# Software pipelining of the prompt-attention and sample-attention steps, with the score half of each step issued ahead of the value half of the step before

A Trainium2 kernel in Tile, reviewed for correctness before it was run.

## The reference

~~~python
import math
import jax, jax.numpy as jnp
from jax import lax
import numpy as np
D_MODEL = 2048
BATCH = 1
SEQ = 512
DEPTH = 1
DEC_BATCH = 8
DEC_SEQ = 8
PAST_LEN = 512
PAGE_SIZE = 128
N_HEADS = 8
N_KV_HEADS = 2
HEAD_DIM = 128
GROUP = N_HEADS // N_KV_HEADS
D_ATTN = N_HEADS * HEAD_DIM
D_KV = N_KV_HEADS * HEAD_DIM
IDX_HEADS = 8
IDX_DIM = 64
TOPK_MAX = 256
Q_BLOCK = 128
N_BUCKETS = 32
MAX_DISTANCE = 128
D_CONV = D_MODEL // 2
CONV_WIDTH = 31
EPS = 1e-6
NEG = -1e30
SPLITS = (('q', D_ATTN), ('k', D_KV), ('v', D_KV), ('z_attn', D_ATTN),
          ('q_idx', IDX_HEADS * IDX_DIM), ('k_idx', IDX_DIM), ('w_idx', IDX_HEADS),
          ('glu_val', D_CONV), ('glu_gate', D_CONV), ('z_conv', D_CONV),
          ('gate_attn', D_MODEL), ('gate_conv', D_MODEL))
D_IN = sum(w for _, w in SPLITS)
kernel_name = 'dsa_conformer_gated_hybrid_step'
def rms_norm(x, g):
    xf = x.astype(jnp.float32)
    y = xf * lax.rsqrt(jnp.mean(xf * xf, axis=-1, keepdims=True) + EPS)
    return y.astype(x.dtype) * g
def layer_norm(x, g, b):
    xf = x.astype(jnp.float32)
    mu = jnp.mean(xf, axis=-1, keepdims=True)
    var = jnp.mean(jnp.square(xf - mu), axis=-1, keepdims=True)
    return ((xf - mu) * lax.rsqrt(var + EPS)).astype(x.dtype) * g + b
def t5_bucket(dist):
    n = jnp.maximum(dist, 0)
    max_exact = N_BUCKETS // 2
    ratio = jnp.log(jnp.maximum(n, 1).astype(jnp.float32) / max_exact) / math.log(MAX_DISTANCE / max_exact)
    large = jnp.minimum(max_exact + (ratio * (N_BUCKETS - max_exact)).astype(jnp.int32), N_BUCKETS - 1)
    return jnp.where(n < max_exact, n, large)
def split_columns(h):
    out = {}
    off = 0
    for name, w in SPLITS:
        out[name] = h[..., off:off + w]
        off += w
    return out
def dsa_block(q, q_idx, w_idx, q_pos, k, v, k_idx, rel_bias, top_k):
    f32 = jnp.float32
    B, Tq = q.shape[0], q.shape[1]
    L = k.shape[1]
    dots = jnp.einsum('bthd,bsd->bths', q_idx.astype(f32), k_idx.astype(f32)) * (IDX_DIM ** -0.5)
    score = jnp.einsum('bths,bth->bts', jax.nn.relu(dots), w_idx.astype(f32)) * (IDX_HEADS ** -0.5)
    causal = jnp.arange(L, dtype=jnp.int32)[None, :] <= q_pos[:, None]
    score = jnp.where(causal[None], score, -jnp.inf)
    _, sel = lax.top_k(score, top_k)
    valid = sel <= q_pos[None, :, None]
    gather = jax.vmap(lambda arr, idx: arr[idx])
    k_sel = gather(k, sel)
    v_sel = gather(v, sel)
    qg = q.reshape(B, Tq, N_KV_HEADS, GROUP, HEAD_DIM)
    logits = jnp.einsum('btkgd,btjkd->btkgj', qg.astype(f32), k_sel.astype(f32)) * (HEAD_DIM ** -0.5)
    bias = rel_bias.astype(f32)[t5_bucket(q_pos[None, :, None] - sel)]
    bias = bias.reshape(B, Tq, top_k, N_KV_HEADS, GROUP).transpose(0, 1, 3, 4, 2)
    logits = jnp.where(valid[:, :, None, None, :], logits + bias, NEG)
    probs = jax.nn.softmax(logits, axis=-1)
    out = jnp.einsum('btkgj,btjkd->btkgd', probs.astype(v.dtype), v_sel)
    return out.reshape(B, Tq, D_ATTN).astype(q.dtype)
def decoder_layer(x, k_past, v_past, kidx_past, conv_past, ln_g, w_in, conv_w, conv_b,
                  conv_norm_g, conv_norm_b, w_pw, b_pw, w_up_attn, w_up_conv, w_out, rel_bias):
    B, T, _ = x.shape
    P = k_past.shape[1]
    L = P + T
    top_k = min(TOPK_MAX, L // 4)
    c = split_columns(rms_norm(x, ln_g) @ w_in)
    q = c['q'].reshape(B, T, N_HEADS, HEAD_DIM)
    k_new = c['k'].reshape(B, T, N_KV_HEADS, HEAD_DIM)
    v_new = c['v'].reshape(B, T, N_KV_HEADS, HEAD_DIM)
    kidx_new = c['k_idx']
    q_idx = c['q_idx'].reshape(B, T, IDX_HEADS, IDX_DIM)
    w_idx = c['w_idx']
    k_all = jnp.concatenate([k_past, k_new], axis=1)
    v_all = jnp.concatenate([v_past, v_new], axis=1)
    kidx_all = jnp.concatenate([kidx_past, kidx_new], axis=1)
    qb = min(Q_BLOCK, T)
    if T % qb:
        qb = T
    nb = T // qb
    def to_blocks(a):
        return a.reshape(B, nb, qb, *a.shape[2:]).swapaxes(0, 1)
    q_pos = (P + jnp.arange(T, dtype=jnp.int32)).reshape(nb, qb)
    def attend(blk):
        qb_, qi_, wi_, pos_ = blk
        return dsa_block(qb_, qi_, wi_, pos_, k_all, v_all, kidx_all, rel_bias, top_k)
    attn = lax.map(attend, (to_blocks(q), to_blocks(q_idx), to_blocks(w_idx), q_pos))
    attn = attn.swapaxes(0, 1).reshape(B, T, D_ATTN)
    branch_attn = (attn * jax.nn.silu(c['z_attn'])) @ w_up_attn
    u = c['glu_val'] * jax.nn.sigmoid(c['glu_gate'])
    u_pad = jnp.concatenate([conv_past, u], axis=1)
    dw = lax.conv_general_dilated(u_pad, conv_w[:, None, :], window_strides=(1,), padding='VALID',
                                  dimension_numbers=('NWC', 'WIO', 'NWC'),
                                  feature_group_count=D_CONV) + conv_b
    conv_out = jax.nn.silu(layer_norm(dw, conv_norm_g, conv_norm_b)) @ w_pw + b_pw
    branch_conv = (conv_out * jax.nn.silu(c['z_conv'])) @ w_up_conv
    merged = jax.nn.sigmoid(c['gate_attn']) * branch_attn + jax.nn.sigmoid(c['gate_conv']) * branch_conv
    y = x + merged @ w_out
    return y, k_new, v_new, kidx_new, u_pad[:, -(CONV_WIDTH - 1):]
def setup_inputs(seed: int = 0) -> dict:
    key = jax.random.key(seed)
    ks = jax.random.split(key, 24)
    n_pages = PAST_LEN // PAGE_SIZE
    n_used = DEC_BATCH * n_pages
    n_phys = n_used + max(1, n_used // 4)
    nrm = jax.random.normal
    f32 = jnp.float32
    page_table = jax.random.permutation(ks[0], n_phys)[:n_used].astype(jnp.int32).reshape(DEC_BATCH, n_pages)
    return {
        'x_prompt': nrm(ks[1], (BATCH, SEQ, D_MODEL), f32),
        'x_sample': nrm(ks[2], (DEC_BATCH, DEC_SEQ, D_MODEL), f32),
        'cache_k': nrm(ks[3], (DEPTH, n_phys, PAGE_SIZE, N_KV_HEADS, HEAD_DIM), f32),
        'cache_v': nrm(ks[4], (DEPTH, n_phys, PAGE_SIZE, N_KV_HEADS, HEAD_DIM), f32),
        'cache_kidx': nrm(ks[5], (DEPTH, n_phys, PAGE_SIZE, IDX_DIM), f32),
        'state_conv': 0.5 * nrm(ks[6], (DEPTH, DEC_BATCH, CONV_WIDTH - 1, D_CONV), f32),
        'page_table': page_table,
        'ln_g': 1.0 + 0.02 * nrm(ks[7], (DEPTH, D_MODEL), f32),
        'w_in': nrm(ks[8], (DEPTH, D_MODEL, D_IN), f32) * D_MODEL ** -0.5,
        'conv_w': nrm(ks[9], (DEPTH, CONV_WIDTH, D_CONV), f32) * CONV_WIDTH ** -0.5,
        'conv_b': 0.02 * nrm(ks[10], (DEPTH, D_CONV), f32),
        'conv_norm_g': 1.0 + 0.02 * nrm(ks[11], (DEPTH, D_CONV), f32),
        'conv_norm_b': 0.02 * nrm(ks[12], (DEPTH, D_CONV), f32),
        'w_pw': nrm(ks[13], (DEPTH, D_CONV, D_CONV), f32) * D_CONV ** -0.5,
        'b_pw': 0.02 * nrm(ks[14], (DEPTH, D_CONV), f32),
        'w_up_attn': nrm(ks[15], (DEPTH, D_ATTN, D_MODEL), f32) * D_ATTN ** -0.5,
        'w_up_conv': nrm(ks[16], (DEPTH, D_CONV, D_MODEL), f32) * D_CONV ** -0.5,
        'w_out': nrm(ks[17], (DEPTH, D_MODEL, D_MODEL), f32) * D_MODEL ** -0.5,
        'rel_bias': 0.5 * nrm(ks[18], (N_BUCKETS, N_HEADS), f32),
        'final_g': 1.0 + 0.02 * nrm(ks[19], (D_MODEL,), f32),
    }
def reference(x_prompt, x_sample, cache_k, cache_v, cache_kidx, state_conv, page_table,
              ln_g, w_in, conv_w, conv_b, conv_norm_g, conv_norm_b, w_pw, b_pw,
              w_up_attn, w_up_conv, w_out, rel_bias, final_g):
    def gather_pages(pool):
        g = pool[page_table]
        return g.reshape(g.shape[0], g.shape[1] * g.shape[2], *g.shape[3:])
    B = x_prompt.shape[0]
    dt = x_prompt.dtype
    xp, xs = x_prompt, x_sample
    kp_l, vp_l, ip_l, cp_l = [], [], [], []
    ks_l, vs_l, is_l, cs_l = [], [], [], []
    for layer in range(DEPTH):
        params = (ln_g[layer], w_in[layer], conv_w[layer], conv_b[layer], conv_norm_g[layer],
                  conv_norm_b[layer], w_pw[layer], b_pw[layer], w_up_attn[layer],
                  w_up_conv[layer], w_out[layer], rel_bias)
        xp, kp, vp, ip, cp = decoder_layer(
            xp,
            jnp.zeros((B, 0, N_KV_HEADS, HEAD_DIM), dt),
            jnp.zeros((B, 0, N_KV_HEADS, HEAD_DIM), dt),
            jnp.zeros((B, 0, IDX_DIM), dt),
            jnp.zeros((B, CONV_WIDTH - 1, D_CONV), dt),
            *params)
        xs, ks_, vs_, is_, cs_ = decoder_layer(
            xs,
            gather_pages(cache_k[layer]),
            gather_pages(cache_v[layer]),
            gather_pages(cache_kidx[layer]),
            state_conv[layer],
            *params)
        kp_l.append(kp); vp_l.append(vp); ip_l.append(ip); cp_l.append(cp)
        ks_l.append(ks_); vs_l.append(vs_); is_l.append(is_); cs_l.append(cs_)
    y_prompt = rms_norm(xp, final_g)
    y_sample = rms_norm(xs, final_g)
    return (y_prompt, y_sample,
            jnp.stack(kp_l), jnp.stack(vp_l), jnp.stack(ip_l), jnp.stack(cp_l),
            jnp.stack(ks_l), jnp.stack(vs_l), jnp.stack(is_l), jnp.stack(cs_l))
_first_inputs = setup_inputs
def setup_inputs(seed=0):
    import zlib
    import numpy as np
    out = dict(_first_inputs(seed))
    spreads = {}
    factors = {'conv_b': 7.649,
     'conv_norm_g': 25.733,
     'conv_norm_b': 26.047,
     'b_pw': 8.0,
     'final_g': 8.464,
     'cache_k': 3.078,
     'cache_kidx': 2.764,
     'rel_bias': 4.879}
    for name, (base, spread) in spreads.items():
        noise = np.random.default_rng([zlib.crc32(name.encode()), seed]).standard_normal(out[name].shape)
        drawn = base * np.exp(spread * noise) if base else spread * noise
        out[name] = __import__('jax').numpy.asarray(drawn.astype(out[name].dtype))
    for name, factor in factors.items():
        out[name] = (out[name] * factor).astype(out[name].dtype)
    return out
_narrow_inputs = setup_inputs
def setup_inputs(seed=0):
    out = dict(_narrow_inputs(seed))
    wider = {'conv_norm_g': 3.24, 'conv_norm_b': 3.23, 'b_pw': 7.45, 'final_g': 3.27}
    for name, times in wider.items():
        mean = out[name].mean()
        out[name] = (mean + times * (out[name] - mean)).astype(out[name].dtype)
    return out
_drawn_inputs = setup_inputs
def setup_inputs(seed=0):
    import zlib
    import numpy as np
    out = dict(_drawn_inputs(seed))
    spreads = {}
    factors = {}
    for name, (base, spread) in spreads.items():
        noise = np.random.default_rng([zlib.crc32(name.encode()), seed]).standard_normal(out[name].shape)
        drawn = base * np.exp(spread * noise) if base else spread * noise
        out[name] = __import__('jax').numpy.asarray(drawn.astype(out[name].dtype))
    for name, factor in factors.items():
        out[name] = (out[name] * factor).astype(out[name].dtype)
    return out
~~~

## The kernel before

This version passed the check below.

Parts that the change does not touch are left out, as marked.

~~~python
import math
from contextlib import ExitStack, contextmanager, nullcontext
import numpy as np
import concourse.bass as bass
import concourse.tile as tile
from concourse import mybir
F32 = mybir.dt.float32
R = mybir.dt.float32r
BF = mybir.dt.bfloat16
I32 = mybir.dt.int32
AF = mybir.ActivationFunctionType
OP = mybir.AluOpType
AX = mybir.AxisListType
PSUM = bass.MemoryType.PSUM
DRAM = bass.MemoryType.DRAM
D = 2048
SEQ = 512
NB = 8
TS = 8
T = SEQ + NB * TS
HS = (slice(0, 256), slice(256, T))
T2 = T // 2
TS2 = (slice(0, T2), slice(T2, T))
HN = (256, T - 256)
NH = 8
PAST = 512
D_IN = 10312
C_Q, C_K, C_V, C_Z, C_QI, C_KI = 0, 1024, 1280, 1536, 2560, 3072
C_GV, C_GG, C_ZC, C_GA, C_GC = 3144, 4168, 5192, 6216, 8264
CW = 31
EPS = 1e-6
FMAX = float(np.finfo(np.float32).max)
LOW = -3.0e38
NEG = -1e30
BL = 648
NWARM = 20
CO = {}
def _consts():
    n = 0
    parts = []
    def add(name, a):
# ... lines 42 to 45 left out
        n += a.shape[1]
        parts.append(f)
    add("ident", np.eye(128))
    r = np.arange(128)
# ... lines 50 to 65 left out
    add("hsum", m.reshape(128, 256))
    dist = np.maximum(519 - np.arange(BL), 0)
    large = 16 + (np.log(np.maximum(dist, 1) / 16.0) / math.log(8.0) * 16).astype(np.int64)
    bucket = np.where(dist < 16, dist, np.minimum(large, 31))
    add("bucket", (np.arange(32)[:, None] == bucket[None, :]).astype(np.float32))
    return np.concatenate(parts, 1)
CONSTS = _consts()
def build(tc, I, O):
# ... lines 74 to 86 left out
    def ap(h, off, dims):
        return bass.AP(tensor=h.tensor, offset=h.offset + off, ap=[list(d) for d in dims])
    per = ctx.enter_context(tc.tile_pool(name="per", bufs=1))
    ps = ctx.enter_context(tc.tile_pool(name="ps", bufs=1, space=PSUM))
    dr = ctx.enter_context(tc.tile_pool(name="dr", bufs=1, space=DRAM))
    def pw(name="pw"):
        return ps.tile([128, 512], F32, name=name, tag="w", bufs=3)
    def po(name="po"):
        return ps.tile([128, 512], F32, name=name, tag="o", bufs=1)
    def st(name="st"):
        return per.tile([128, T], F32, name=name, tag="st", bufs=3)
    zs_d = dr.tile([NH, 128, T], F32, name="zs_d")
    q_d = dr.tile([NH, 128, T], F32, name="q_d")
    dw_d = dr.tile([8, 128, T], F32, name="dw_d")
    s_d = dr.tile([8, 128, T], F32, name="s_d")
    a_d = dr.tile([NH, 128, T], F32, name="a_d")
    zc_d = dr.tile([8, 128, T], F32, name="zc_d")
    ga_d = dr.tile([16, 128, T], F32, name="ga_d")
    gc_d = dr.tile([16, 128, T], F32, name="gc_d")
    row_d = dr.tile([8, BL], F32, name="row_d")
    bias_d = dr.tile([8, 128 * BL], F32, name="bias_d")
    ncc = CONSTS.shape[1]
    cst = per.tile([128, CO["expand"][0]], F32, name="cst")
    def C(name, p=128):
        a, b = CO[name]
        return cst[:p, a:b]
    ident = C("ident")
    def weight_unit(w, width, c0, n, kt0, lvl=0):
        with pri(lvl) if lvl is not None else nullcontext():
            raw = per.tile([128, 8, 128], F32, name="wraw", tag="wraw", bufs=3)
            dma(raw[:, :, :n], ap(w, kt0 * 128 * width + c0, [[width, 128], [128 * width, 8], [1, n]]))
            return split(raw, n)
    def split(raw, n=128):
        k = raw.shape[1]
        hi = per.tile([128, 8, 128], R, name="whi", tag="whi", bufs=3)[:, :k, :n]
        s.copy(hi, raw[:, :, :n])
        lo = per.tile([128, 8, 128], R, name="wlo", tag="wlo", bufs=2)[:, :k, :n]
        v.tensor_sub(lo, raw[:, :, :n], hi.bitcast(F32))
        return hi, lo
    def strassen(pool, w, width, ca, cb, A, ev, kts=16, lvl=6, EV=1):
        n = kts // 2
        with pri(0):
            raws = []
            for c0, half, tag in ((ca, 0, "wx"), (cb, 0, "wraw"), (cb, 1, "wraw"), (ca, 1, "wx")):
                t = (per.tile([128, 8, 128], F32, name="wraw", tag="wraw", bufs=3) if tag == "wraw" else
                     pool.tile([128, 8, 128], F32, name="wx", tag="wx", bufs=2))[:, :n]
                dma(t, ap(w, half * n * 128 * width + c0, [[width, 128], [128 * width, n], [1, 128]]))
                raws.append(t)
            b11, b12, b22, b21 = raws
            t2 = pool.tile([128, 8, 128], F32, name="t2", tag="wt", bufs=2)[:, :n]
            t3 = pool.tile([128, 8, 128], F32, name="t3", tag="wt", bufs=2)[:, :n]
        def bank():
            return ps.tile([128, 512], F32, name="mms", tag="mm", bufs=4)[:, :T2]
        def product(raw, x):
            p = ps.tile([128, 512], F32, name="mms", tag="mm", bufs=4)[:, :T2]
            with pri(0):
                hi, lo = split(raw)
            with pri(lvl):
                for k in range(n):
                    for j, (a, part) in enumerate(((hi, 0), (hi, 1), (lo, 0))):
                        pe.matmul(p, a[:, k], A[x](part, k), start=(k == 0 and j == 0), stop=(k == n - 1 and j == 2))
            return p
        def kept():
            return pool.tile([128, T2], F32, name="sk", tag="sk", bufs=6)
# ... lines 151 to 187 left out
    def block(w, width, c0, x, n=128, kts=16, lvl=6, hs=(0, 1), units=None):
        p = {h: ps.tile([128, 512], F32, name=f"mm{h}", tag="mm", bufs=4) for h in hs}
        for u in range(kts // 8):
            hi, lo = units[u] if units else weight_unit(w, width, c0, n, u * 8)
            with pri(lvl):
                for k in range(8):
                    kt = u * 8 + k
                    for j, (a, part) in enumerate(((hi, 0), (hi, 1), (lo, 0))):
                        for h in hs:
                            pe.matmul(p[h][:n, :HN[h]], a[:, k, :n], x(part, kt, h),
                                      start=(kt == 0 and j == 0), stop=(kt == kts - 1 and j == 2))
        return p
    def halves(p):
        return [(p[h][:, :HN[h]], HS[h]) for h in range(2)]
    def rsqrt(pool, var, shape, tag, tiles=None, last=True):
        if tiles:
            r, t = tiles
        else:
            r = pool.tile(shape, F32, name="rs_r", tag=tag + "r", bufs=2)
            t = pool.tile(shape, F32, name="rs_t", tag=tag + "t", bufs=2)
# ... lines 208 to 212 left out
        if not last:
            return r, t
        v.tensor_mul(r, r, t)
        return r
    X = [per.tile([128, 2, 8, T], R, name=f"x{i}", tag=f"x{i}") for i in range(2)]
    xk = lambda part, kt: X[kt // 8][:, part, kt % 8]
    cp = per.tile([128, 8, 36], F32, name="cp")
    idx = per.tile([128, 8], I32, name="idx")
    TILES = [(i * 128, 128) for i in range(4)] + [(512, 64)]
    def xrows(i):
        return (ap(I["x_prompt"], i * 128 * D, [[D, 128], [1, D]]) if i < 4
                else ap(I["x_sample"], 0, [[D, 64], [1, D]]))
    with tc.tile_pool(name="p0", bufs=1) as p0, pri(-1):
        one = p0.tile([128, 1], F32, name="one")
        v.memset(one, 1.0)
        s.activation(one, one, AF.Sqrt)
        ptr = p0.tile([128, 32], I32, name="ptr")
        ptf = p0.tile([128, 8], F32, name="ptf")
        xt = [p0.tile([128, D], F32, name=f"xt{i}") for i in range(5)]
        ss = p0.tile([128, 5, 3], F32, name="ss")
        g.memset(ss, 0.0)
        glin = p0.tile([16, 128], F32, name="glin")
        gcol = p0.tile([128, 16], F32, name="gcol")
        def load(i):
            for cs in (slice(0, D // 2), slice(D // 2, D)):
                dma(xt[i][:TILES[i][1], cs], xrows(i)[:, cs])
        wz = p0.tile([128, 512], BF, name="wz")
        v.memset(wz, 0.0)
        pz = ps.tile([128, 512], F32, name="pz", tag="o", bufs=1)
        for _ in range(NWARM):
            pe.matmul(pz, wz[:, :128], wz, start=True, stop=True)
        load(0)
        dma(cst[:, :128], ap(I["consts"], 0, [[ncc, 128], [1, 128]]))
        dma(glin, ap(I["ln_g"], 0, [[128, 16], [1, 128]]))
        load(1)
        dma(ptr, ap(I["page_table"], 0, [[0, 128], [1, 32]]))
        units = [weight_unit(I["w_in"], D_IN, C_KI, 72, u, lvl=None) for u in (0, 8)]
        for i in (2, 3, 4):
            load(i)
        dma(cst[:, 128:], ap(I["consts"], 128, [[ncc, 128], [1, CO["expand"][0] - 128]]))
        pt = ps.tile([128, 512], F32, name="pt", tag="w", bufs=3)
        pe.transpose(pt[:, :16], glin, ident[:16, :16])
        v.tensor_copy(gcol, pt[:, :16])
        PT_TAGS = (("mm", "w"), ("w", "w", "w", "o"))
        SQ = [[("A", 0, 1024), ("D", 1024, 2048)], [("A", 0, 1024), ("A", 1024, 1536), ("D", 1536, 2048)]] + \
             [[("A", 0, 1024), ("D", 1024, 2048)]] * 2 + [[("A", 0, 1024), ("A", 1024, 1536), ("D", 1536, 2048)]]
        SCALE = [(0, 1, "D"), (1, 3, "P"), (3, 4, "D"), (4, 8, "P"), (8, 12, "P"), (12, 16, "P")]
        junk = p0.tile([128, 2, D // 2], BF, name="junk")
        for h, tiles in enumerate(((0, 1), (2, 3, 4))):
# ... lines 262 to 271 left out
            var, rt, rr = (p0.tile([128, 3], F32, name=nm, tag=nm, bufs=2)[:, :m] for nm in ("var", "rt", "rr"))
# ... lines 273 to 286 left out
            for kt in range(16):
                tag = PT_TAGS[h][kt % len(PT_TAGS[h])]
                pt = ps.tile([128, 512], F32, name="pt", tag=tag, bufs={"mm": 4, "w": 3, "o": 1}[tag])
# ... lines 290 to 302 left out
        v.tensor_copy(idx, ptf)
    xin = lambda part, kt, h: xk(part, kt)[:, HS[h]]
    win = lambda c0, n=128, lvl=6: block(I["w_in"], D_IN, c0, xin, n, 16, lvl)
    p1c = tc.tile_pool(name="p1", bufs=1)
    p1 = p1c.__enter__()
    pAc = tc.tile_pool(name="pA", bufs=1)
    pA = pAc.__enter__()
    CH, TK, EV = 3, 5, 1
    with pri(CH):
        cs2 = p1.tile([128, 512], F32, name="cs2", tag="L", bufs=2)
        dma(cs2[:64], ap(I["consts"], CO["expand"][0], [[ncc, 64], [1, 512]]))
        expand = p1.tile([64, 512], BF, name="expand")
        v.tensor_copy(expand, cs2[:64])
        hsum = p1.tile([128, 4, 64], F32, name="hsum", tag="PT", bufs=2)
        dma(hsum, ap(I["consts"], CO["hsum"][0], [[ncc, 128], [64, 4], [1, 64]]))
        onehot = p1.tile([32, BL], F32, name="onehot", tag="A")
        dma(onehot, ap(I["consts"], CO["bucket"][0], [[ncc, 32], [1, BL]]))
        rb = p1.tile([32, 8], F32, name="rb")
        dma(rb, I["rel_bias"])
        brow = p1.tile([8, BL], F32, name="brow", tag="ktok")
# ... lines 323 to 326 left out
        dma(row_d, brow)
        dma(ap(bias_d, 0, [[BL, 128], [128 * BL, 8], [1, BL]]), ap(row_d, 0, [[0, 128], [BL, 8], [1, BL]]))
        bias_s = p1.tile([128, 520], F32, name="bias_s")
        for b2 in range(2):
            dma(bias_s[b2 * 64:(b2 + 1) * 64], ap(bias_d, 7, [[128 * BL, 8], [BL - 1, 8], [1, 520]]))
    def gather(out, cache, width, b):
        src = ap(cache, 0, [[width, 40 * 32], [1, width]])
        return g.indirect_dma_start(out=out, out_offset=None, in_=src,
                                    in_offset=bass.IndirectOffsetOnAxis(ap=idx[:, b:b + 1], axis=0))
    p = block(I["w_in"], D_IN, C_KI, xin, 72, units=units)
    kwQ = p1.tile([128, T + 512], F32, name="kwQ", tag="kcT", bufs=2)
    kwT = kwQ[:72, :T]
    QB = kwQ[:, T:].rearrange("p (j c) -> p j c", j=4)
    kst = p1.tile([128, SEQ], R, name="kst", tag="kcT", bufs=2)
    KN = p1.tile([128, 4, 8], F32, name="KN")
    kwt = p1.tile([128, 5, 72], F32, name="kwt")
    wsc = p1.tile([128, 4, 8], F32, name="wsc")
    wcol = p1.tile([128, 4], F32, name="wcol")
    wsel = p1.tile([128, 4, 64], F32, name="wsel", tag="aTs")
    SC = 0.125 / math.sqrt(8.0)
# ... lines 347 to 349 left out
    with pri(CH):
# ... lines 351 to 364 left out
        wt = p1.tile([128, 4, 8], F32, name="wt", tag="PN")
# ... lines 366 to 372 left out
    NW, NQ = SEQ - 128, T - 128
    qa = pA.tile([128, 2, 6, NW], R, name="qa")
    qb = p1.tile([128, 2, 2, NW], R, name="qb", tag="A")
    qdup = lambda part, h: qa[:, part, h] if h < 6 else qb[:, part, h - 6]
    qi = p1.tile([128, 4, 64], F32, name="qi", tag="qsm")
    for c in range(4):
        p = ps.tile([128, 512], F32, name="mm1", tag="mm", bufs=4)
# ... lines 380 to 406 left out
    with pri(CH):
        sc[4] = p1.tile([64, 6 + 520], F32, name="sc4")
        acc = po()
        accn = pw()
        for j in range(4):
            kic = p1.tile([128, 2, 256], F32, name="kic", tag="zt", bufs=2)
            for e in range(2):
                gather(kic[:, e, :], I["cache_kidx"], 256, 2 * j + e)
            kip = p1.tile([128, 4, 2, 64], F32, name="kip", tag="bt", bufs=2)
# ... lines 416 to 419 left out
            kt_ = p1.tile([128, 512], F32, name="kicT", tag="PT", bufs=2)
# ... lines 421 to 423 left out
            rl = p1.tile([128, 520], F32, name="rl", tag="L", bufs=2)
# ... lines 425 to 433 left out
    def scores(i):
        W = 128 * (i + 1)
        t = p1.tile([128, W], F32, name=f"sc{i}")
        sc[i] = t
        with pri(CH):
            for h in range(8):
# ... lines 440 to 443 left out
                rl = p1.tile([128, 520], F32, name="rl", tag="L", bufs=2)
# ... lines 445 to 451 left out
    def select(i, rounds):
        t = sc[i]
        n = t.shape[0]
        with pri(TK):
            for _ in range(rounds):
                m8 = p1.tile([128, 8], F32, name="m8", tag="m8", bufs=2)
# ... lines 458 to 465 left out
    am = p1.tile([64, T], BF, name="am")
    with pri(TK):
        v.tensor_scalar(am[:, :512], sc[4][:, 6:518], -FMAX, NEG, op0=OP.not_equal, op1=OP.mult)
        t8 = p1.tile([64, 8], F32, name="t8")
# ... lines 470 to 473 left out
    kh = p1.tile([128, 2, SEQ], R, name="kh")
    kl = p1.tile([128, 2, SEQ], R, name="kl")
    kTs = p1.tile([128, 2, 64], F32, name="kTs")
    vt = p1.tile([128, 5, 256], F32, name="vt")
# ... lines 478 to 486 left out
    ktok = p1.tile([128, 5, 256], F32, name="ktok", tag="ktok")
# ... lines 488 to 510 left out
    pBc = tc.tile_pool(name="pB", bufs=1)
    pB = pBc.__enter__()
    for h in range(NH):
        p = win(C_Q + 128 * h)
        qT = st("qT")
        with pri(EV):
            for src, sl in halves(p):
                s.copy(qT[:, sl], src)
            dma(q_d[h], qT)
    qsm = p1.tile([128, 8, 8, 8], F32, name="qsm", tag="qsm")
    with pri(CH):
        qss = p1.tile([128, NH, 64], F32, name="qss", tag="zt", bufs=2)
        dma(qss, ap(q_d, 512, [[T, 128], [128 * T, NH], [1, 64]]))
        v.tensor_copy(qsm.rearrange("p b h t -> p h b t"), qss.rearrange("p h (b t) -> p h b t", b=8))
    def silu_store(c0, dst):
# ... lines 526 to 528 left out
            for src, sl in halves(p):
                s.activation(z[:, sl], src, AF.Sigmoid)
            for src, sl in halves(p):
                v.tensor_mul(z[:, sl], z[:, sl], src)
            dma(dst, z)
    def gate_store(c0, dst):
        p = win(c0)
        z = st("gt")
        with pri(EV):
            for src, sl in halves(p):
                s.activation(z[:, sl], src, AF.Sigmoid)
            dma(dst, z)
    with pri(CH):
        cpar = p1.tile([35, 1024], F32, name="cpar", tag="kcT", bufs=2)
        dma(cpar[:31], ap(I["conv_w"], 0, [[1024, 31], [1, 1024]]))
        for r, nm in enumerate(("conv_b", "conv_norm_g", "conv_norm_b", "b_pw")):
            dma(cpar[31 + r:32 + r], ap(I[nm], 0, [[1024, 1], [1, 1024]]))
        for q in range(2):
            pt = pw()
            for c in range(4):
                pe.transpose(pt[:, c * 36:c * 36 + 35], cpar[:, (q * 4 + c) * 128:(q * 4 + c + 1) * 128],
                             ident[:35, :35])
            s.copy(cp[:, q * 4:q * 4 + 4, :35], pt[:, :144].rearrange("p (c x) -> p c x", c=4)[:, :, :35])
        dma(ap(O["conv_sample"], 0, [[30 * 1024, 8], [1, 22 * 1024]]),
            ap(I["state_conv"], 8 * 1024, [[30 * 1024, 8], [1, 22 * 1024]]))
    def conv_tile(c):
        pg = win(C_GG + 128 * c)
        sg = st("sg")
        with pri(EV):
            for src, sl in halves(pg):
                s.activation(sg[:, sl], src, AF.Sigmoid)
        pv = win(C_GV + 128 * c)
        u = pB.tile([128, 30 + SEQ + 8 * 38], F32, name="u", tag="u", bufs=2)
        up = u[:, :30 + SEQ]
        us = u[:, 30 + SEQ:].rearrange("p (b w) -> p b w", b=8)
        with pri(EV):
            v.memset(up[:, :30], 0.0)
            v.tensor_mul(up[:, 30:286], pv[0][:, :256], sg[:, :256])
            v.tensor_mul(up[:, 286:], pv[1][:, :256], sg[:, 256:SEQ])
            v.tensor_mul(us[:, :, 30:], pv[1][:, 256:320].rearrange("p (b t) -> p b t", b=8),
                         sg[:, SEQ:].rearrange("p (b t) -> p b t", b=8))
        with pri(CH):
            stt = p1.tile([120, 2, 128], F32, name="stt", tag="stt", bufs=2)
            dma(stt, ap(I["state_conv"], c * 128, [[1024, 120], [120 * 1024, 2], [1, 128]]))
            pt = pw()
            for q in range(2):
                pe.transpose(pt[:, q * 120:(q + 1) * 120], stt[:, q], ident[:120, :120])
            s.copy(us[:, :, :30], pt[:, :240].rearrange("p (b w) -> p b w", b=8))
            tail = p1.tile([128, 94], F32, name="tail", tag="tail")
            v.tensor_copy(tail[:, :30], up[:, SEQ:])
            v.tensor_copy(tail[:, 30:].rearrange("p (b t) -> p b t", b=8), us[:, :, 30:])
            pt = pw()
            pe.transpose(pt[:94, :128], tail, ident)
            utok = p1.tile([94, 128], F32, name="utok", tag="utok")
            s.copy(utok, pt[:94, :128])
            dma(ap(O["conv_prompt"], c * 128, [[1024, 30], [1, 128]]), utok[:30])
            for b in range(8):
                dma(ap(O["conv_sample"], (b * 30 + 22) * 1024 + c * 128, [[1024, 8], [1, 128]]),
                    utok[30 + 8 * b:38 + 8 * b])
        with pri(TK):
            dw = pB.tile([128, T], F32, name="dw", tag="dw", bufs=2)
            o1 = dw[:, :SEQ]
            o2 = dw[:, SEQ:]
            for w in range(CW):
                k1 = cp[:, c, w:w + 1]
                a1 = up[:, w:w + SEQ]
                if w == 0:
                    v.tensor_scalar(o1, a1, k1, cp[:, c, 31:32], op0=OP.mult, op1=OP.add)
                else:
                    v.scalar_tensor_tensor(o1, a1, k1, o1, op0=OP.mult, op1=OP.add)
            for b in (0, 4):
                x = us[:, b:b + 4, :8]
                x = bass.AP(tensor=x.tensor, offset=x.offset, ap=[list(x.ap[0]), [38, 4], [1, 8], [1, CW]])
                tp = pB.tile([128, 4, 8, CW], F32, name="tp", tag="tp")
                v.tensor_tensor(tp, x, cp[:, c, None, None, :CW].to_broadcast([128, 4, 8, CW]), op=OP.mult)
                v.tensor_reduce(o2[:, b * 8:b * 8 + 32].rearrange("p (b t) -> p b t", b=4), tp, AX.X, OP.add)
            v.tensor_scalar(o2, o2, cp[:, c, 31:32], None, op0=OP.add)
            dma(dw_d[c], dw)
    SCALE = 128 ** -0.5
    def softmax(Lt, W, mx):
        nm = p1.tile([128, 1], F32, name="nm", tag="nm", bufs=4)
        v.tensor_scalar(nm, mx, -1.0, None, op0=OP.mult)
        sm = p1.tile([128, 1], F32, name="sm", tag="sm", bufs=4)
        s.activation(Lt[:, :W], Lt[:, :W], AF.Exp, bias=nm, accum_out=sm)
        ri = p1.tile([128, 1], F32, name="ri", tag="ri", bufs=4)
        v.reciprocal(ri, sm)
        return ri
    def prompt_head(h):
        kv = h // 4
        bt = p1.tile([128, 512], F32, name="bt", tag="bt", bufs=2)
        dma(bt, ap(bias_d, h * 128 * BL + 135, [[BL - 1, 128], [1, 512]]))
        zt = p1.tile([128, 512], F32, name="zt", tag="zt", bufs=2)
        dma(zt, zs_d[h][:, :512])
        qf_ = pB.tile([128, 512], F32, name="qf", tag="qf", bufs=2)
        dma(qf_, q_d[h][:, :512])
        out = po()
        for i in range(4):
            W = 128 * (i + 1)
            S = pw()
            qf = qf_[:, i * 128:(i + 1) * 128]
            qh = p1.tile([128, 128], R, name="qh", tag="qh", bufs=2)
            ql = p1.tile([128, 128], R, name="ql", tag="ql", bufs=2)
            s.copy(qh, qf)
            g.tensor_sub(ql, qf, qh.bitcast(F32))
            for j, (a, x) in enumerate(((qh, kh), (qh, kl), (ql, kh))):
                pe.matmul(S[:, :max(W, 256)], a, x[:, kv, :max(W, 256)], start=(j == 0), stop=(j == 2))
            Lt = p1.tile([128, T], F32, name="Lt", tag="L", bufs=2)
            v.scalar_tensor_tensor(Lt[:, :W], S[:, :W], SCALE, bt[:, 384 - 128 * i:], op0=OP.mult, op1=OP.add)
            mask = C("dmask") if i == 0 else sc[i]
            mx = p1.tile([128, 1], F32, name="mx", tag="mx", bufs=4)
            v.tensor_tensor_reduce(Lt[:, :W], Lt[:, :W], mask, 1.0, LOW, OP.add, OP.max, mx)
            ri = softmax(Lt, W, mx)
            s.activation(Lt[:, :W], Lt[:, :W], AF.Copy, scale=ri)
            pt = pw()
            for b in range(i + 1):
                pe.transpose(pt[:, b * 128:(b + 1) * 128], Lt[:, b * 128:(b + 1) * 128], ident)
            PT = p1.tile([128, 512], F32, name="PT", tag="PT", bufs=2)
            s.copy(PT[:, :W], pt[:, :W])
            for b in range(i + 1):
                pe.matmul(out[:, i * 128:(i + 1) * 128], vt[:, b, kv * 128:(kv + 1) * 128],
                          PT[:, b * 128:(b + 1) * 128], start=(b == 0), stop=(b == i))
        at = p1.tile([128, 512], F32, name="at", tag="zt", bufs=2)
        v.tensor_mul(at, out, zt)
        dma(a_d[h][:, :512], at)
    aTs = p1.tile([128, NH, 64], F32, name="aTs", tag="aTs")
    def sample_group(G):
        vc = p1.tile([128, 2, 1024], F32, name="vc", tag="A")
        kcTs = []
        for b2 in range(2):
            b = 2 * G + b2
            gather(vc[:, b2, :], I["cache_v"], 1024, b)
            kc = p1.tile([128, 4, 256], F32, name="kc", tag="ktok")
            gather(kc.rearrange("p r f -> p (r f)"), I["cache_k"], 1024, b)
            kcT = p1.tile([128, 2, 512], F32, name="kcT", tag="kcT", bufs=2)
            kcTs.append(kcT)
            for kv in range(2):
                pt = pw()
                for r in range(4):
                    pe.transpose(pt[:, r * 128:(r + 1) * 128], kc[:, r, kv * 128:(kv + 1) * 128], ident)
                s.copy(kcT[:, kv].rearrange("q (p r) -> q r p", r=4), pt.rearrange("q (r p) -> q r p", r=4))
        SA = pw()
        SB = pw()
        ex = expand[:, G * 128:(G + 1) * 128]
        pe.matmul(SA, ex, am[:, :512], start=True, stop=False)
        pe.matmul(SB[:, :64], ex, am[:, 512:], start=True, stop=False)
        for b2 in range(2):
            for kv in range(2):
                q = 32 * (2 * b2 + kv)
                ql = qsm[:, 2 * G + b2, 4 * kv:4 * kv + 4, :].rearrange("p h t -> p (h t)")
                pe.matmul(SA[q:q + 32], ql, kcTs[b2][:, kv, :], start=False, stop=True, tile_position=(0, q))
                pe.matmul(SB[q:q + 32, :64], ql, kTs[:, kv], start=False, stop=True, tile_position=(0, q))
        Lt = p1.tile([128, T], F32, name="Ls", tag="L", bufs=2)
        v.scalar_tensor_tensor(Lt[:, :512], SA, SCALE, bias_s[:, :512], op0=OP.mult, op1=OP.add)
        v.scalar_tensor_tensor(Lt[:, 512:].rearrange("p (b t) -> p b t", b=8),
                               SB[:, :64].rearrange("p (b t) -> p b t", b=8), SCALE,
                               bias_s[:, 512:][:, None, :].to_broadcast([128, 8, 8]), op0=OP.mult, op1=OP.add)
        mx = p1.tile([128, 1], F32, name="mx", tag="mx", bufs=4)
        v.tensor_reduce(mx, Lt, AX.X, OP.max)
        ri = softmax(Lt, T, mx)
        pt = pw()
        pn = pw()
        for r in range(4):
            pe.transpose(pt[:, r * 128:(r + 1) * 128], Lt[:, :512].rearrange("q (p r) -> q r p", r=4)[:, r, :], ident)
        pe.transpose(pn[:64, :128], Lt[:, 512:], ident)
        PT = p1.tile([128, 4, 128], F32, name="PTs", tag="PT", bufs=2)
        s.copy(PT.rearrange("p r q -> p (r q)"), pt)
        PN = p1.tile([64, 128], F32, name="PN", tag="PN")
        s.copy(PN, pn[:64, :128])
        out = po()
        for b2 in range(2):
            for kv in range(2):
                q = 32 * (2 * b2 + kv)
                for r in range(4):
                    pe.matmul(out[q:q + 32, :128], PT[:, r, q:q + 32],
                              vc[:, b2, r * 256 + kv * 128:r * 256 + kv * 128 + 128],
                              start=(r == 0), stop=False, tile_position=(0, q))
                pe.matmul(out[q:q + 32, :128], PN[:, q:q + 32], vt[:64, 4, kv * 128:(kv + 1) * 128],
                          start=False, stop=True, tile_position=(0, q))
        os_ = p1.tile([128, 128], F32, name="os_", tag="os", bufs=1)
        s.activation(os_, out[:, :128], AF.Copy, scale=ri)
        pt2 = pw()
        pe.transpose(pt2[:, :128], os_, ident)
        for b2 in range(2):
            b = 2 * G + b2
            v.tensor_copy(aTs[:, :, b * 8:(b + 1) * 8],
                          pt2[:, b2 * 64:(b2 + 1) * 64].rearrange("p (h t) -> p h t", h=8))
    with pri(CH):
        for c in range(8):
            if c < 4:
                for h in (2 * c, 2 * c + 1):
                    silu_store(C_Z + 128 * h, zs_d[h])
            else:
                silu_store(C_ZC + 128 * (c - 4), zc_d[c - 4])
            conv_tile(c)
            if c < 4:
                prompt_head(2 * c)
                sample_group(c)
                prompt_head(2 * c + 1)
        zss = p1.tile([128, NH, 64], F32, name="zss", tag="zt", bufs=2)
        dma(zss, ap(zs_d, 512, [[T, 128], [128 * T, NH], [1, 64]]))
        v.tensor_mul(zss, zss, aTs)
        dma(ap(a_d, 512, [[T, 128], [128 * T, NH], [1, 64]]), zss)
    pBc.__exit__(None, None, None)
    p1c.__exit__(None, None, None)
    pSc = tc.tile_pool(name="pS", bufs=1)
    pS = pSc.__enter__()
    p3c = tc.tile_pool(name="p3", bufs=1)
    p3 = p3c.__enter__()
    for c in range(4, 8):
        silu_store(C_ZC + 128 * c, zc_d[c])
    s12 = pS.tile([128, 2, 2, 8, T2], R, name="s12", tag="big")
    s1, s2 = s12[:, 0], s12[:, 1]
    s4 = p3.tile([128, 2, 8, T2], R, name="s4")
    def quarter(i, k):
        return X[k][:, :, :, TS2[i]]
    def whole(dst, q, c):
        v.tensor_add(dst, q.bitcast(F32)[:, 0, c], q.bitcast(F32)[:, 1, c])
    def parts(dst, src, c):
        s.copy(dst[:, 0, c], src)
        v.tensor_sub(dst[:, 1, c], src, dst.bitcast(F32)[:, 0, c])
    with pri(CH):
        for q in range(4):
            c = slice(2 * q, 2 * q + 2)
            f = p3.tile([128, 4, 2, T2], F32, name="f", tag="dwl")
            whole(f[:, 0], quarter(1, 0), c)
            whole(f[:, 1], quarter(1, 1), c)
            v.tensor_add(f[:, 1], f[:, 0], f[:, 1])
            parts(s1, f[:, 1], c)
            whole(f[:, 2], quarter(0, 0), c)
            v.tensor_sub(f[:, 2], f[:, 1], f[:, 2])
            parts(s2, f[:, 2], c)
            whole(f[:, 3], quarter(0, 1), c)
            v.tensor_sub(f[:, 3], f[:, 3], f[:, 2])
            parts(s4, f[:, 3], c)
        for q in range(4):
            c = slice(2 * q, 2 * q + 2)
            f = p3.tile([128, 4, 2, T2], F32, name="f", tag="dwl")
            whole(f[:, 0], quarter(0, 0), c)
            whole(f[:, 1], quarter(1, 0), c)
            v.tensor_sub(f[:, 0], f[:, 0], f[:, 1])
            parts(quarter(1, 0), f[:, 0], c)
    XA = {"A11": lambda part, k: X[0][:, part, k, TS2[0]], "A12": lambda part, k: X[1][:, part, k, TS2[0]],
          "A22": lambda part, k: X[1][:, part, k, TS2[1]], "S3": lambda part, k: X[0][:, part, k, TS2[1]],
          "S1": lambda part, k: s1[:, part, k], "S2": lambda part, k: s2[:, part, k],
          "S4": lambda part, k: s4[:, part, k]}
    def gate_pair(c0, dst, j):
        z = [st("gt") for _ in range(2)]
        def ev(i, b, x):
            s.activation(z[b][:, TS2[i]], x, AF.Sigmoid)
            if (i, b) in ((0, 1), (1, 0)):
                dma(dst[j + b], z[b])
        strassen(p3, I["w_in"], D_IN, c0 + 128 * j, c0 + 128 * (j + 1), XA, ev)
    for c0, dst in ((C_GA, ga_d), (C_GC, gc_d)):
        for j in range(0, 16, 2):
            gate_pair(c0, dst, j)
    with pri(CH):
        ones = p3.tile([128, 128], F32, name="ones")
        v.memset(ones, 1.0 / 1024)
        for h in range(2):
            sl, n = TS2[h], T2
            dw = p3.tile([128, 8, T2], F32, name="dwl", tag="dwl")
            dma(dw, ap(dw_d, h * T2, [[T, 128], [128 * T, 8], [1, n]]))
            def tmp(name):
                return p3.tile([128, T2], F32, name=name, tag="lnt", bufs=5)
            acc = tmp("acc")
            v.tensor_add(acc, dw[:, 0], dw[:, 1])
            for c in range(2, 8):
                v.tensor_add(acc, acc, dw[:, c])
            pm = pw()
            pe.matmul(pm[:, :n], ones, acc, start=True, stop=True)
            mean = tmp("mean")
            s.copy(mean, pm[:, :n])
            sqs = tmp("sqs")
            for c in range(8):
                v.tensor_sub(dw[:, c], dw[:, c], mean)
                sq = sqs if c == 0 else tmp("sq")
                s.activation(sq, dw[:, c], AF.Square)
                if c:
                    v.tensor_add(sqs, sqs, sq)
            pv_ = pw()
            pe.matmul(pv_[:, :n], ones, sqs, start=True, stop=True)
            var = tmp("var")
            v.tensor_scalar(var, pv_[:, :n], EPS, None, op0=OP.add)
            rs = rsqrt(p3, var, None, None, (tmp("rs"), tmp("rt")))
            for c in range(8):
                x = dw[:, c]
                v.tensor_mul(x, x, rs)
# ... lines 816 to 822 left out
    p2c = tc.tile_pool(name="p2", bufs=1)
    p2 = p2c.__enter__()
    def parts_of(dst, src_d):
        with pri(CH):
            for k in range(8):
# ... lines 828 to 830 left out
                v.tensor_sub(dst[:, 1, k], t, dst.bitcast(F32)[:, 0, k])
        return lambda part, kt, h: dst[:, part, kt, HS[h]]
    sx = parts_of(pS.tile([128, 2, 8, T], R, name="sT", tag="big"), s_d)
    ax = parts_of(per.tile([128, 2, 8, T], R, name="aT", tag="x0"), a_d)
    cT = per.tile([128, 2, 8, T], R, name="cT", tag="x1")
    cx = lambda part, kt, h: cT[:, part, kt, HS[h]]
    for c in range(8):
        with pri(CH):
            zc = p2.tile([128, T], F32, name="zc", tag="g1", bufs=2)
# ... lines 840 to 846 left out
    m = pS.tile([128, 16, T], F32, name="m", tag="big")
    NE = 6
    me = p2.tile([128, 2, NE, HN[1]], R, name="me", tag="dw")
    for j in range(16):
        with pri(CH):
            ga = p2.tile([128, T], F32, name="ga", tag="g1", bufs=2)
            dma(ga, ga_d[j])
            gc = p2.tile([128, T], F32, name="gc", tag="g2", bufs=2)
# ... lines 855 to 867 left out
    mh = per.tile([128, 16, T], R, name="mh", tag="x1")
    ml = per.tile([128, 16, T], R, name="ml", tag="x0")
    mx = lambda part, kt, h: (me[:, part, kt] if h and kt < NE else (ml if part else mh)[:, kt, HS[h]])
    with pri(EV):
        for h in (1, 0):
# ... lines 873 to 876 left out
    ROWS = [[(0, 128), (128, 128)], [(256, 128), (384, 128), (512, 64)]]
    fg = p2.tile([128, D], F32, name="fg", tag="stt")
    with pri(CH):
        dma(fg, ap(I["final_g"], 0, [[0, 128], [1, D]]))
        one = p2.tile([128, 1], F32, name="one2")
        v.memset(one, 1.0)
        s.activation(one, one, AF.Sqrt)
    for h in (1, 0):
        y = pS.tile([128, 4, D], F32, name="y4", tag="big") if h else p2.tile([128, 2, D], F32, name="y2", tag="dw")
        ys = [y[:, i] for i in range(3 if h else 2)]
        ssq = p2.tile([128, 3, 5], F32, name="ssq", tag="ssq", bufs=2)
# ... lines 888 to 896 left out
        def residual(j, p, lvl=6):
# ... lines 898 to 905 left out
            with pri(EV):
# ... lines 907 to 910 left out
                if k is None:
                    return
                cs = slice((0, 512, 1024, 1536, 1920)[k], 128 * (j + 1))
                w = cs.stop - cs.start
                for i, (t0, n) in enumerate(ROWS[h]):
                    junk = p2.tile([128, 512], F32, name="junk", tag="g1", bufs=2)
# ... lines 917 to 924 left out
        for j in range(16):
            p = block(I["w_out"], D, 128 * j, mx, hs=(h,))
            if last:
                residual(*last)
# ... lines 929 to 932 left out
        with pri(EV):
            tot = p2.tile([128, 3], F32, name="tot", tag="tot", bufs=2)
# ... lines 935 to 937 left out
            rs = p2.tile([128, 3], F32, name="rs", tag="rs", bufs=2)
# ... lines 939 to 955 left out
_INS = ["x_prompt", "x_sample", "cache_k", "cache_v", "cache_kidx", "state_conv", "page_table", "ln_g", "w_in",
        "conv_w", "conv_b", "conv_norm_g", "conv_norm_b", "w_pw", "b_pw", "w_up_attn", "w_up_conv", "w_out",
        "rel_bias", "final_g"]
_OUTS = [("y_prompt", (1, 512, 2048)), ("y_sample", (8, 8, 2048)), ("k_prompt", (1, 1, 512, 2, 128)),
# ... lines 960 to 962 left out
def kernel(**inputs):
# ... lines 964 to 967 left out
    for name in _INS:
        a = np.ascontiguousarray(inputs[name])
        arrays["in_" + name] = a
        I[name] = nc.dram_tensor("in_" + name, a.shape, mybir.dt.from_np(a.dtype), kind="ExternalInput").ap()
    arrays["in_consts"] = CONSTS
    I["consts"] = nc.dram_tensor("in_consts", CONSTS.shape, F32, kind="ExternalInput").ap()
    for name, shape in _OUTS:
        O[name] = nc.dram_tensor("out_" + name, shape, F32, kind="ExternalOutput").ap()
    with tile.TileContext(nc, schedule_with_timeline_sim=True) as tc:
        build(tc, I, O)
    r = _run(nc, [arrays], core_ids=[0])
    return tuple(r.results[0]["out_" + name] for name, _ in _OUTS)
~~~

## The change

The change splits every attention step into a score half (QK matmuls, bias, mask, softmax) and a value half (transposes, PV matmuls, output). A `run` helper issues the score half of the next step before the value half of the previous one, so TensorE has score matmuls to do while VectorE and ScalarE finish a softmax. The pipeline carries on across prompt heads, sample groups and the iterations of the `c` loop, and one final `waiting.pop()()` drains it.

~~~diff
--- before.py
+++ after.py
@@ -614,16 +614,31 @@
         v.reciprocal(ri, sm)
         return ri
     def prompt_head(h):
         kv = h // 4
-        bt = p1.tile([128, 512], F32, name="bt", tag="bt", bufs=2)
-        dma(bt, ap(bias_d, h * 128 * BL + 135, [[BL - 1, 128], [1, 512]]))
-        zt = p1.tile([128, 512], F32, name="zt", tag="zt", bufs=2)
-        dma(zt, zs_d[h][:, :512])
-        qf_ = pB.tile([128, 512], F32, name="qf", tag="qf", bufs=2)
-        dma(qf_, q_d[h][:, :512])
-        out = po()
-        for i in range(4):
+        got = {}
+        def first(i):
+            if i == 0:
+                load()
+            got[i] = scores_of(i)
+        def second(i):
+            if i == 0:
+                got["out"] = po()
+            values_of(i, got[i], got["out"])
+            if i == 3:
+                at = p1.tile([128, 512], F32, name="at", tag="zt", bufs=2)
+                v.tensor_mul(at, got["out"], got["zt"])
+                dma(a_d[h][:, :512], at)
+        def load():
+            bt = p1.tile([128, 512], F32, name="bt", tag="bt", bufs=2)
+            dma(bt, ap(bias_d, h * 128 * BL + 135, [[BL - 1, 128], [1, 512]]))
+            zt = p1.tile([128, 512], F32, name="zt", tag="zt", bufs=2)
+            dma(zt, zs_d[h][:, :512])
+            qf_ = pB.tile([128, 512], F32, name="qf", tag="qf", bufs=2)
+            dma(qf_, q_d[h][:, :512])
+            got.update(bt=bt, zt=zt, qf=qf_)
+        def scores_of(i):
+            bt, qf_ = got["bt"], got["qf"]
             W = 128 * (i + 1)
             S = pw()
             qf = qf_[:, i * 128:(i + 1) * 128]
             qh = p1.tile([128, 128], R, name="qh", tag="qh", bufs=2)
@@ -638,21 +653,29 @@
             mx = p1.tile([128, 1], F32, name="mx", tag="mx", bufs=4)
             v.tensor_tensor_reduce(Lt[:, :W], Lt[:, :W], mask, 1.0, LOW, OP.add, OP.max, mx)
             ri = softmax(Lt, W, mx)
             s.activation(Lt[:, :W], Lt[:, :W], AF.Copy, scale=ri)
+            return Lt
+        def values_of(i, Lt, out):
+            W = 128 * (i + 1)
             pt = pw()
             for b in range(i + 1):
                 pe.transpose(pt[:, b * 128:(b + 1) * 128], Lt[:, b * 128:(b + 1) * 128], ident)
             PT = p1.tile([128, 512], F32, name="PT", tag="PT", bufs=2)
             s.copy(PT[:, :W], pt[:, :W])
             for b in range(i + 1):
                 pe.matmul(out[:, i * 128:(i + 1) * 128], vt[:, b, kv * 128:(kv + 1) * 128],
                           PT[:, b * 128:(b + 1) * 128], start=(b == 0), stop=(b == i))
-        at = p1.tile([128, 512], F32, name="at", tag="zt", bufs=2)
-        v.tensor_mul(at, out, zt)
-        dma(a_d[h][:, :512], at)
+        return [(lambda i=i: first(i), lambda i=i: second(i)) for i in range(4)]
     aTs = p1.tile([128, NH, 64], F32, name="aTs", tag="aTs")
     def sample_group(G):
+        got = {}
+        def second():
+            sample_values(G, *got["x"])
+        def first():
+            got["x"] = sample_scores(G)
+        return [(first, second)]
+    def sample_scores(G):
         vc = p1.tile([128, 2, 1024], F32, name="vc", tag="A")
         kcTs = []
         for b2 in range(2):
             b = 2 * G + b2
@@ -683,9 +706,10 @@
                                SB[:, :64].rearrange("p (b t) -> p b t", b=8), SCALE,
                                bias_s[:, 512:][:, None, :].to_broadcast([128, 8, 8]), op0=OP.mult, op1=OP.add)
         mx = p1.tile([128, 1], F32, name="mx", tag="mx", bufs=4)
         v.tensor_reduce(mx, Lt, AX.X, OP.max)
-        ri = softmax(Lt, T, mx)
+        return Lt, softmax(Lt, T, mx), vc
+    def sample_values(G, Lt, ri, vc):
         pt = pw()
         pn = pw()
         for r in range(4):
             pe.transpose(pt[:, r * 128:(r + 1) * 128], Lt[:, :512].rearrange("q (p r) -> q r p", r=4)[:, r, :], ident)
@@ -711,8 +735,15 @@
         for b2 in range(2):
             b = 2 * G + b2
             v.tensor_copy(aTs[:, :, b * 8:(b + 1) * 8],
                           pt2[:, b2 * 64:(b2 + 1) * 64].rearrange("p (h t) -> p h t", h=8))
+    waiting = []
+    def run(steps):
+        for first, second in steps:
+            first()
+            if waiting:
+                waiting.pop()()
+            waiting.append(second)
     with pri(CH):
         for c in range(8):
             if c < 4:
                 for h in (2 * c, 2 * c + 1):
@@ -720,11 +751,12 @@
             else:
                 silu_store(C_ZC + 128 * (c - 4), zc_d[c - 4])
             conv_tile(c)
             if c < 4:
-                prompt_head(2 * c)
-                sample_group(c)
-                prompt_head(2 * c + 1)
+                run(prompt_head(2 * c))
+                run(sample_group(c))
+                run(prompt_head(2 * c + 1))
+        waiting.pop()()
         zss = p1.tile([128, NH, 64], F32, name="zss", tag="zt", bufs=2)
         dma(zss, ap(zs_d, 512, [[T, 128], [128 * T, NH], [1, 64]]))
         v.tensor_mul(zss, zss, aTs)
         dma(ap(a_d, 512, [[T, 128], [128 * T, NH], [1, 64]]), zss)
~~~

## The check

The check is the build for the chip, then a run in the instruction-level simulator with its race detector on. The run must end, and the outputs must be finite and agree with the reference within bounds. The ways it can end:

A. it passes
B. a data race: two accesses to the same memory (SBUF, PSUM or DRAM) that nothing orders, a PSUM bank conflict among them
C. a semaphore race: a wait that different increments can meet, or an increment or clear that is not ordered with a wait and can change what the wait sees
D. deadlock or hang: instructions wait on each other for ever, whether the build finds the cycle, the simulator stops, or the run times out
E. NaN or inf turns up in an output or on the way
F. wrong values: finite, but they differ from the reference by more than the check allows
G. a read of memory that was never written or still holds another tile's data, or an access out of bounds
H. the build refuses the kernel: no space, an operand or instruction that the hardware rules do not allow, or a check of the builder such as low-precision accumulation
I. the chip stops the program with an error

## The review, before the run

The arithmetic is the same as before. What changes is program order, and with it how long each tile stays live. The review therefore counts live tiles per tag against `bufs`.

**Order produced by `run`.** Each step does `first()` and then `waiting.pop()()`. For one `c` the order is:
- head 2c: F0, (older S3), F1, S0, F2, S1, F3, S2;
- sample group: Fs, then S3 of head 2c;
- head 2c+1: F0, Ss, F1, S0, F2, S1, F3, S2.

S3 of head 2c+1 stays in `waiting` across the next `silu_store` and `conv_tile` calls. It runs only after F0 of head 2c+2.

**Tag "L", 2 slots.** `Lt` of step n lives until the value half of n, and step n+1 takes the second slot. Step n+2 is issued after the value half of n. Two are live at most, and `Ls` fits the same pattern. Safe.

**PSUM "w", 3 banks.** `S`, `SA`, `SB`, `pt`, `pn` and `pt2` are all drained within their own half. Safe.

**PSUM "o", 1 bank.** `got["out"] = po()` is called in S0, and S3 of a head always precedes Ss or the next head's S0. The value halves run in order, so the single bank passes along in order. Safe.

**"A" (`vc`), "ktok", "kcT", "PT", "PN", "os".** `vc` is held from Fs to Ss, and no other "A" tile is written between. The rest stay within one half. Safe.

**"ri", 4 slots.** The sample `ri` is read one step later, and only one newer `ri` is allocated meanwhile. Safe.

**"bt" and "qf", 2 slots each.** Both are read only in score halves, so the previous head has finished with them by S3. Safe.

**Tag "zt", 2 slots.** This place deserves the least trust. Two kinds of tile share the tag inside a head: `zt`, loaded in `load()` during F0, and `at`, first written in S3 by `v.tensor_mul(at, got["out"], got["zt"])`. That multiply is also the last reader of `zt`. Before the change the order was zt, at, zt, at, so a slot was always free for `at`. First-write order now, with the head number:

1. `zt0` (F0 of head 0) takes one slot.
2. `at0` (S3 of head 0, after Fs) takes the other. The multiply frees `zt0`.
3. `zt1` (F0 of head 1) takes the slot of `zt0`.
4. `zt2` (F0 of head 2, in `c = 1`) takes the slot of `at0` once its store to `a_d` is done.
5. `at1` (S3 of head 1, issued after F0 of head 2) needs a slot.

At step 5 both slots are held. `zt1` is released only after the multiply that writes `at1`, so that instruction waits on itself. `zt2` is released only after S3 of head 2. That needs a slot for `at2`, which comes later in the tag. It also needs the "o" bank, which `out` of head 1 holds until the same blocked multiply.

The scheduler cannot escape by placing `at1` before `zt2`, because first writes within a tag follow code order and `load()` comes first. No slot can ever be freed.

Within one `c` the sample step hides the problem, because S3 of head 2c precedes the load of head 2c+1. The boundary from `c = 0` to `c = 1` has no step between the two heads, so it is exposed there. A third "zt" buffer, a separate tag for `at`, or popping the waiting step before `load()` would remove it.

**Other checks.** The closures bind `i=i`, and `got` is local to each head. The final drain precedes the read of `aTs` and the `zss` multiply. Shapes, dtypes, matmul flags and `tile_position` are unchanged. `a_d` and `zs_d` accesses go through tiles that the framework tracks. No new uninitialised read appears.

The cycle is over slots, so it should be found when the kernel is built, before any value is computed.

Chances: A 4%, B 1%, C 0.5%, D 91%, E 0.5%, F 1%, G 1%, H 1%, I 0%.
Forecast: D

## The result

The version deadlocked.

~~~text
DeadlockException: Deadlock detected!
Tile vc_5134 (needed by I-5137, InstDMACopy from kernel.py::334) is waiting for a slot of tag 'A' of pool 'p1' (bufs=1); all of that tag's slots are held by vc_4274.
Tile stt_6558 (needed by I-6559, InstDMACopy from kernel.py::572) is waiting for a slot of tag 'stt' (without tag= or offset=, a tile's tag is its name) of pool 'p1' (bufs=2); all of that tag's slots are held by stt_4954, stt_5814.
Tile at_4192 (needed by I-4193, InstTensorTensor from kernel.py::629) is waiting for a slot of tag 'zt' of pool 'p1' (bufs=2); all of that tag's slots are held by zt_3494, zt_4158.
Tile qf_5216 (needed by I-5217, InstDMACopy from kernel.py::637) is waiting for a slot of tag 'qf' (without tag= or offset=, a tile's tag is its name) of pool 'pB' (bufs=2); all of that tag's slots are held by qf_4356, qf_5020.
Tile po_4214 (needed by I-4219, InstMatmult from kernel.py::666) is waiting for a slot of tag 'o' of pool 'ps' (bufs=1); all of that tag's slots are held by po_3574.
Tile bt_5212 (needed by I-5213, InstDMACopy from kernel.py::633) is waiting for a slot of tag 'bt' (without tag= or offset=, a tile's tag is its name) of pool 'p1' (bufs=2); all of that tag's slots are held by bt_4352, bt_5016.
Tile PT_4269 (needed by I-4270, InstTensorCopy from kernel.py::664) is waiting for a slot of tag 'PT' (without tag= or offset=, a tile's tag is its name) of pool 'p1' (bufs=2); all of that tag's slots are held by PT_4217, PT_4242.
Tile kc_5158 (needed by I-5161, InstDMACopy from kernel.py::334) is waiting for a slot of tag 'ktok' of pool 'p1' (bufs=1); all of that tag's slots are held by kc_5138.
Tile qh_4467 (needed by I-4469, InstTensorCopy from kernel.py::646) is waiting for a slot of tag 'qh' (without tag= or offset=, a tile's tag is its name) of pool 'p1' (bufs=2); all of that tag's slots are held by qh_4416, qh_4441.
Tile pw_4378 (needed by I-4383, InstMatmult from kernel.py::716) is waiting for a slot of tag 'w' of pool 'ps' (bufs=3); all of that tag's slots are held by pw_4265, pw_4338, pw_4377.
Tile u_6553 (needed by I-6554, InstMemset from kernel.py::565) is waiting for a slot of tag 'u' (without tag= or offset=, a tile's tag is its name) of pool 'pB' (bufs=2); all of that tag's slots are held by u_4949, u_5809.
Tile tail_5820 (needed by I-5821, InstTensorCopy from kernel.py::578) is waiting for a slot of tag 'tail' (without tag= or offs
  line 1008, in kernel: with tile.TileContext(nc, schedule_with_timeline_sim=True) as tc:
~~~

## The repair

A later version passed the same check. Against the failing version:

~~~diff
--- before.py
+++ after.py
@@ -619,21 +619,21 @@
         def first(i):
             if i == 0:
                 load()
             got[i] = scores_of(i)
         def second(i):
             if i == 0:
                 got["out"] = po()
             values_of(i, got[i], got["out"])
             if i == 3:
-                at = p1.tile([128, 512], F32, name="at", tag="zt", bufs=2)
-                v.tensor_mul(at, got["out"], got["zt"])
-                dma(a_d[h][:, :512], at)
+                zt = got["zt"]
+                v.tensor_mul(zt, got["out"], zt)
+                dma(a_d[h][:, :512], zt)
         def load():
             bt = p1.tile([128, 512], F32, name="bt", tag="bt", bufs=2)
             dma(bt, ap(bias_d, h * 128 * BL + 135, [[BL - 1, 128], [1, 512]]))
             zt = p1.tile([128, 512], F32, name="zt", tag="zt", bufs=2)
             dma(zt, zs_d[h][:, :512])
             qf_ = pB.tile([128, 512], F32, name="qf", tag="qf", bufs=2)
             dma(qf_, q_d[h][:, :512])
             got.update(bt=bt, zt=zt, qf=qf_)
         def scores_of(i):
~~~

## Why

**The fault.** Two tiles of every head share the tag "zt" with `bufs=2`. `load()` allocates `zt` and fills it with `dma(zt, zs_d[h][:, :512])`. The last value step allocates `at = p1.tile([128, 512], F32, name="at", tag="zt", bufs=2)` and writes it with `v.tensor_mul(at, got["out"], got["zt"])`. That multiply is also the last reader of the head's own `zt`, so it needs a new slot before it can release the old one.

Before the change, a head wrote `at` before the next head loaded its `zt`, so the second slot was available. Now `run` calls `first()` before `waiting.pop()()`. For `c` below 3, the last value step of head 2c+1 stays in `waiting` until the first score step of head 2c+2 has been issued, and that step calls `load()`.

**Which trip.** The numbers allow a count.
- `bt_5016` and `bt_5212` straddle `vc_5134`, so they are the even and odd head of one `c`. `bt_4352` lies 860 before `bt_5212`, and 860 is also the distance from `vc_4274` to `vc_5134`, so one `c` spans 860 numbers.
- The tiles `u_4949`, `u_5809` and `u_6553` are 860 and 744 apart. The shorter step fits `c` = 3 to 4, where one `silu_store` drops out. `u_4949` is then `c` = 2 and `bt_5016` is head 4.
- `zt` is two numbers after `bt`. Going back 860 from heads 4 and 3 gives `zt_4158` for head 2 and `zt_3494` for head 1.
- From `zt_4158`, the rest of head 2's first score step ends at 4180. Head 1's last value step then takes a `pt`, four transposes, a `PT`, a copy and four matmuls, and its `at` gets 4192.

**The cycle.** In code order: `zt_3494` (head 1), `zt_4158` (head 2), `at_4192` (head 1). The two earlier tiles hold both slots, and the later `at_4192` waits for one.
- `zt_3494` is released only after I-4193, which is the instruction that waits.
- `zt_4158` is released only after head 2's multiply. That writes a later tile of the same tag, and tiles of a tag get slots in code order. It also needs head 2's output bank.

The second hold appears in the message. In code order `po_3574` comes before `po_4214`. The earlier one is head 1's output, read by the blocked multiply, and the later one, head 2's output, waits for the single "o" bank.

**The rest of the list follows from this.** `PT_4217` and `PT_4242` serve head 2's first two value steps, whose matmuls need `po_4214`, so `PT_4269` waits behind them. `pw_4265` then cannot be drained, and other "w" banks stay held. The entries for `vc`, `kc`, `bt`, `qf`, `qh`, `u`, `stt` and `tail` come later in code, and none is needed to close the cycle. The message is cut off, so not every listed wait can be traced.

**The repair.** The lines `v.tensor_mul(zt, got["out"], zt)` and `dma(a_d[h][:, :512], zt)` do the work. The product overwrites `zt` in its own slot, so the last value step asks for no slot. The tag then holds one tile per head. Head 1's multiply and store can run while head 2's `zt` holds the other slot, and they release head 1's slot before head 3 loads.

This removes the cause and does not merely silence the check. `zt = got["zt"]` only gives the tile a name. The order in `run`, the sample halves and the final drain are unchanged: the order in `run` exposed the shared tag, but it did not have to change. The later version passed the same check.

Other cures are not run: a third "zt" slot, a tag of its own for `at`, or running the waiting step before the next head's `load()`. Whether extra slots fit in SBUF is not shown.

## On a chip

No harm on a chip is shown, because no program exists to run: the exception is raised while the kernel is built, at the exit of the `TileContext`. The objection is still real and not over-strict, since with two slots, given in the order of the first writes, the code as written cannot go on; this rests on the tool message and the code.

## The review in hindsight

The review named the fault, the place and the letter. The deciding step was to list the first writes of tag "zt" across the boundary from `c = 0` to `c = 1` and reach "At step 5 both slots are held". The message shows that state: `at_4192` waiting while `zt_3494` and `zt_4158`, counted out as heads 1 and 2, hold both slots.

Two further steps made the argument complete. It saw that the multiply writing `at1` is also the last reader of `zt1`, so the instruction waits on itself. It also closed the escape through `zt2` by slot order and by the "o" bank, which `po_4214` waiting on `po_3574` confirms. It explained why heads 2c and 2c+1 escape: the sample step lies between them.

The tags it called safe, such as "w", "PT", "A" and "bt", do appear in the message. They appear behind the blocked multiply and not as causes, so those verdicts are not refuted.

One small flaw: it said that a third buffer or a separate tag "would remove it" without asking whether the space exists. No run shows that.

## What to carry to other kernels

When a loop body is split so that the next step's first half is issued before the previous step's second half, list the first writes of every tag again in the new order, including across the outer loop's boundary. Look hardest at a tag shared by an input loaded in the first half and an output written in the second half. If the output's instruction is also the input's last reader, it needs a free slot at that moment, and the next step's early load may have taken it. Writing the result in place over the input removes the need, as the passing version here did.
